# A change to a kernel

A Trainium2 kernel in raw Bass. Each change is traced through the code before it is run; then its result is given, and at the end why.

## The inputs

From the reference program:

~~~python
D_MODEL = 2048
BATCH = 1
SEQ = 256
DEPTH = 1
A_HEADS = 8
A_DQK = 64
A_DV = 2 * A_DQK
B_HEADS = 16
B_GROUPS = 4
B_HPG = B_HEADS // B_GROUPS
B_DH = 64
CMP_LEN = 32
CMP_STRIDE = 16
CMP_HIDDEN = 256
SEL_BLOCK = 64
SEL_TOPN = 16
WINDOW = 512
N_NSA_BRANCH = 3
MEM_TOKENS = 256
M_HEADS = 4
M_DH = 256
REL_BUCKETS = 32
REL_MAX_DIST = 1024
PEER_HEADS = 8
PEER_NKEYS = 128
PEER_DKEY = 256
PEER_TOPK = 16
PEER_EXPERTS = PEER_NKEYS * PEER_NKEYS
N_BRANCH = 3
MIX_W = 1024
IN_WIDTHS = (A_HEADS * 2 * A_DQK, A_HEADS * 2 * A_DQK, A_HEADS * A_DV, B_HEADS * B_DH, N_NSA_BRANCH * 2 * B_GROUPS * B_DH, N_NSA_BRANCH * B_HEADS, M_HEADS * M_DH, N_BRANCH * D_MODEL)
C_IN = sum(IN_WIDTHS)
Q_BLOCK = 128
PEER_CHUNK = 128
LN_EPS = 1e-5
FORCE = 1e9
ALPHA = (2 * DEPTH) ** 0.25
BETA = (8 * DEPTH) ** -0.25
kernel_name = 'hybrid_diffattn_nsa_mem_peer_deepnorm'
_drawn_inputs = setup_inputs
def setup_inputs(seed: int = 0) -> dict:
    key = jax.random.key(seed)
    ks = jax.random.split(key, 20)
    f32 = jnp.float32
    nrm = lambda k, shape, sc: jax.random.normal(k, shape, f32) * sc
    return {
        'x': nrm(ks[0], (BATCH, SEQ, D_MODEL), 1.0),
        'mem': nrm(ks[1], (BATCH, MEM_TOKENS, D_MODEL), 1.0),
        'w_in': nrm(ks[2], (DEPTH, D_MODEL, C_IN), D_MODEL ** -0.5),
        'diff_lambda': nrm(ks[3], (DEPTH, 4, A_DQK), 0.1),
        'diff_subln': 1.0 + nrm(ks[4], (DEPTH, A_DV), 0.02),
        'cmp_pe': nrm(ks[5], (DEPTH, 2, CMP_LEN, B_DH), 0.1),
        'cmp_w1': nrm(ks[6], (DEPTH, 2, CMP_LEN * B_DH, CMP_HIDDEN), (CMP_LEN * B_DH) ** -0.5),
        'cmp_w2': nrm(ks[7], (DEPTH, 2, CMP_HIDDEN, B_DH), CMP_HIDDEN ** -0.5),
        'w_mem_kv': nrm(ks[8], (DEPTH, D_MODEL, 2 * M_HEADS * M_DH), D_MODEL ** -0.5),
        'w_branch': nrm(ks[9], (DEPTH, N_BRANCH, MIX_W, D_MODEL), MIX_W ** -0.5),
        'w_out': nrm(ks[10], (DEPTH, D_MODEL, D_MODEL), BETA * D_MODEL ** -0.5),
        'ln1_g': 1.0 + nrm(ks[11], (DEPTH, D_MODEL), 0.02),
        'ln1_b': nrm(ks[12], (DEPTH, D_MODEL), 0.02),
        'peer_wq': nrm(ks[13], (DEPTH, D_MODEL, PEER_HEADS * PEER_DKEY), D_MODEL ** -0.5),
        'peer_keys': nrm(ks[14], (DEPTH, PEER_HEADS, 2, PEER_NKEYS, PEER_DKEY // 2), (PEER_DKEY // 2) ** -0.5),
        'peer_u': nrm(ks[15], (DEPTH, PEER_EXPERTS, D_MODEL), D_MODEL ** -0.5),
        'peer_v': nrm(ks[16], (DEPTH, PEER_EXPERTS, D_MODEL), BETA),
        'ln2_g': 1.0 + nrm(ks[17], (DEPTH, D_MODEL), 0.02),
        'ln2_b': nrm(ks[18], (DEPTH, D_MODEL), 0.02),
        'rel_bias': nrm(ks[19], (REL_BUCKETS, A_HEADS + B_HEADS), 0.3),
    }
def setup_inputs(seed=0):
    import zlib
    import numpy as np
    out = dict(_drawn_inputs(seed))
    spreads = {}
    factors = {'diff_lambda': 4.764, 'diff_subln': 2.971, 'ln2_g': 2.823, 'ln2_b': 2.841}
    for name, (base, spread) in spreads.items():
        noise = np.random.default_rng([zlib.crc32(name.encode()), seed]).standard_normal(out[name].shape)
        drawn = base * np.exp(spread * noise) if base else spread * noise
        out[name] = jnp.asarray(drawn.astype(out[name].dtype))
    for name, factor in factors.items():
        out[name] = (out[name] * factor).astype(out[name].dtype)
    return out
~~~

## The kernel

This version passes the check below. Parts that the changes do not touch are left out, as marked.

~~~python
import math
from contextlib import ExitStack
import numpy as np
import concourse.bass as bass
from concourse import mybir
F32 = mybir.dt.float32
F32R = mybir.dt.float32r
U32 = mybir.dt.uint32
ALU = mybir.AluOpType
ACT = mybir.ActivationFunctionType
AX = mybir.AxisListType
P = 128
T = 256
NT = T // P
D = 2048
DC = D // P
A_HEADS, A_DQK, A_DV = 8, 64, 128
# ... lines 18 to 20 left out
N_CMP = (T - CMP_LEN) // CMP_STRIDE + 1
M_HEADS, M_DH = 4, 256
BUCKETS, MAX_DIST = 32, 1024
HEADS = A_HEADS + B_HEADS
# ... lines 25 to 29 left out
BETA_LAM = 0.8 - 0.6
# ... lines 31 to 34 left out
RING = 3
# ... lines 36 to 52 left out
        at = BASE[name] + s * PER[name] + k
# ... lines 54 to 71 left out
O_X = O_W + RING * 2 * HW
XW = DC * T
O_MISC = O_X + 2 * XW
O_H = SB - NKEYS * T
O_QK = O_H
# ... lines 77 to 79 left out
O_MV = O_NV + NT * NV_W
O_BIAS = O_MV + NT * 1024
O_OT = O_BIAS + HEADS * T
O_LEFT = O_OT + 24 * T
# ... lines 84 to 91 left out
def build(nc, x, x_t, mem_t, stream, w_gate, tab, buckets_rev, lam, subln, pe_cols, w2,
          keys_t, ln1_g, ln1_b, ln2_g, ln2_b, identity, flip, cmp_mask, iotas, out):
    ctx = ExitStack()
    with ctx:
        def sem(name):
            return ctx.enter_context(nc.semaphore(name))
# ... lines 98 to 102 left out
        f32r_parts = [place("split_ring", F32R, O_W, O_X), place("split_x", F32R, O_X, O_MISC),
                      place("split_mix", F32R, O_QK, O_QK + 2 * 24 * T),
                      place("split_mem", F32R, O_BIAS, O_BIAS + 2 * XW)]
# ... lines 106 to 108 left out
        ps = ctx.enter_context(nc.psum_tensor("ps", [P, 8, 512], F32))
        bias_rows = nc.dram_tensor("bias_rows", [HEADS, 384], F32, kind="Internal")
        x1_dram = nc.dram_tensor("x1_dram", [P, NT * D], F32, kind="Internal")
        def at(off, n, height=P):
            return cut(f32_parts, off, n, height)
# ... lines 114 to 119 left out
        x_hl = split_at(O_X, XW)
        mem_hl = split_at(O_BIAS, XW)
        mem_raw, x_raw = at(O_QK, XW), at(O_QK + XW, XW)
        ot_hl = split_at(O_QK, 24 * T)
# ... lines 124 to 126 left out
        rawp = at(O_RAWP, 2 * B_GROUPS * T).rearrange("p (k g t) -> p k g t", k=2, g=B_GROUPS)
        windows = at(O_NV, 2 * 16 * B_GROUPS * N_CMP).rearrange("p (k l n) -> p k l n", k=2, l=16)
        km = at(O_KM, 8 * T).rearrange("p (c t) -> p c t", c=8)
        nv = at(O_NV, NT * NV_W).rearrange("p (t n) -> p t n", t=NT)
        mv = at(O_MV, NT * 1024).rearrange("p (t n) -> p t n", t=NT)
        bias = at(O_BIAS, HEADS * T).rearrange("p (h k) -> p h k", h=HEADS)
        ot = at(O_OT, 24 * T).rearrange("p (c t) -> p c t", c=24)
        hank_a = at(O_OT, 16 * T)
        hank_b = at(O_OT + 16 * T, 8 * T)
        pc = at(O_OT, NT * 1024).rearrange("p (t c n) -> p t c n", t=NT, c=8)
        pct = at(O_RAWP, 8 * T).rearrange("p (c t) -> p c t", c=8)
        pt = [at(O_LEFT + 512 * i, 512) for i in range(2)]
# ... lines 139 to 145 stand in the diff
        nmx = [at(small + 4 * i, 2) for i in range(3)]
        mxs = [at(small + 12 + 4 * i, 2) for i in range(3)]
        sums = [at(small + 24 + 4 * i, 2) for i in range(3)]
        rec = [at(small + 36 + 4 * i, 2) for i in range(3)]
        lam_sb = at(small + 48, 1)
        lam_tmp = at(small + 49, 4)
        subln_sb = at(small + 53, 1)
        bn = at(small + 56, 48).rearrange("p (t c s) -> p t c s", t=NT, c=4)
        mean_var = at(small + 104, 4).rearrange("p (t s) -> p t s", t=NT)
        rstd = at(small + 108, 2)
        eps_sb = at(small + 110, 1)
# ... lines 157 to 161 left out
        cst = at(m + 2852, 64).rearrange("p (a b) -> p a b", a=4)
        assert m + 2916 <= O_H
        w = O_BIAS + 2 * XW
        wgate_sb = at(w, DC * 48).rearrange("p (c n) -> p c n", c=DC)
        lam_in = at(w + 768, 256)
        tab_sb = at(w + 1024, HEADS, BUCKETS)
        rows_sb = at(w + 1056, 384, HEADS)
        brev_sb = at(w + 1440, T, BUCKETS)
        lam_scratch = at(w + 1696, P)
        assert w + 1824 <= SB
        kbd = at(O_QK + RAW_K * T, 256).rearrange("p (j n) -> p j n", j=2)
# ... lines 173 to 179 stand in the diff
        xn = at(O_KM, NT * D).rearrange("p (t n) -> p t n", t=NT)
        gb = [at(O_KM + NT * D + D * k, D) for k in range(2)]
        pq = at(O_H + 28672, DC * T).rearrange("p (c t) -> p c t", c=DC)
        keys = at(O_H + 26624, DC * NKEYS).rearrange("p (c n) -> p c n", c=DC)
        sc = at(O_H + 20480, NT * D).rearrange("p (t n) -> p t n", t=NT)
        hx = at(O_H, NKEYS * T).rearrange("p (j t) -> p j t", j=NKEYS)
        w = O_H + 24576
        vals = at(w, 256).rearrange("p (h c k) -> p h c k", h=PEER_HEADS, c=2)
        idx_u = at(w + 256, 256).bitcast(U32)
        idx_f = at(w + 512, 256).rearrange("p (h c k) -> p h c k", h=PEER_HEADS, c=2)
        comb = at(w + 768, 256)
# ... lines 191 to 203 left out
        s_ring = [sem(f"chunk_landed_{s}") for s in range(RING)]
        s_xt, s_mem, s_first, s_wg, s_w2 = (sem(n) for n in (
            "x_t_landed", "mem_t_landed", "constants_landed", "gate_weights_landed", "w2_landed"))
        s_small = sem("small_inputs_landed")
        s_hi, s_lo = sem("high_part_ready"), sem("low_part_ready")
        s_half = sem("half_multiplied")
        s_w1 = sem("compression_half_used")
        s_xhi, s_xlo = sem("operand_high_ready"), sem("operand_low_ready")
        s_sthi = sem("staged_high_ready")
        s_xn, s_gb, s_x1s, s_keys, s_x1l, s_gb2, s_out = (sem(n) for n in (
            "x_landed", "ln1_params_landed", "x1_stored", "keys_landed", "x1_reloaded",
            "ln2_params_landed", "out_stored"))
        s_chunk = sem("projection_ready")
        s_evac = sem("projection_evacuated")
        s_vev = sem("values_evacuated")
        s_rows, s_rowc, s_rowd, s_hank, s_flip, s_bias = (sem(n) for n in (
            "bias_rows_ready", "bias_rows_copied", "bias_rows_stored", "hankel_landed",
            "bias_flipped", "bias_copied"))
        s_bg, s_gates = sem("gate_logits_ready"), sem("gates_ready")
        s_win = sem("windows_ready")
        s_raw, s_hid, s_hidc, s_w2mm, s_bd = (sem(n) for n in (
            "raw_paired", "cmp_hidden_ready", "cmp_hidden_copied", "cmp_kv_ready", "cmp_kv_copied"))
        s_cs, s_csx, s_cex, s_cp, s_ct, s_ctc = (sem(n) for n in (
            "cmp_scores_ready", "cmp_scores_shifted", "cmp_exp_done", "cmp_probs_ready",
            "cmp_probs_transposed", "cmp_probs_t_copied"))
        s_sc, s_st1, s_exp, s_p, s_tr, s_ptc, s_pv, s_oev = (sem(n) for n in (
# ... lines 230 to 237 stand in the diff
        s_stage, s_y = sem("weights_staged"), sem("wide_product_ready")
        s_v = sem("vector_chain")
        s_a = sem("scalar_chain")
        s_lnv, s_lnr, s_x1, s_x1t, s_x1tc = (sem(n) for n in (
            "variance_ready", "deviation_ready", "x1_ready", "x1_transposed", "x1_t_copied"))
        s_ps, s_psc, s_tke, s_tkx, s_nat, s_natt, s_pick = (sem(n) for n in (
            "key_scores_ready", "key_scores_copied", "topk_shifted", "topk_exp_done",
            "picks_ready", "picks_transposed", "picks_t_copied"))
        s_hot1, s_hotg, s_hotgp, s_hot2v, s_hot2 = (sem(n) for n in (
            "first_keys_ready", "gated_keys_ready", "gated_keys_0_ready", "even_second_keys_ready", "odd_second_keys_ready"))
        s_dist, s_dsq = sem("key_distances_ready"), sem("squared_distances_ready")
        s_g, s_w = sem("gate_matrix_ready"), sem("expert_weights_ready")
        s_lnv2, s_lnr2, s_fin = sem("variance2_ready"), sem("deviation2_ready"), sem("out_ready")
        maps = [("diff", h, mm, 0) for h in range(A_HEADS) for mm in range(2)]
        maps += [("nsa", c, br, half) for c in range(8) for br in range(2) for half in range(2)]
        maps += [("mem", h, 0, 0) for h in range(M_HEADS)]
        NM = len(maps)
        unit_of, units = {}, []
        for k, (kind, _, b, _) in enumerate(maps):
            if kind != "diff" or b == 1:
                unit_of[k] = len(units)
                units.append(k)
# ... lines 260 to 265 stand in the diff
            full = (n - 1) // RING
            with eng.Fori(0, full) as i:
                for s in range(RING):
                    body(i, s, False)
            for k in range(full * RING, n):
                body(k // RING, k % RING, k == n - 1)
        def lows(eng, todo):
            for x in todo:
                eng.wait_ge(s_hi, x.split)
                w_hi, w_lo = w_hl[x.slot]
                eng.tensor_tensor(w_lo, ring[x.slot], w_hi.bitcast(F32), ALU.subtract).then_inc(s_lo, 1)
        block = ctx.enter_context(nc.Block())
        @block.sync
        def _(sp):
# ... lines 280 to 292 left out
                if h - RING < w1_first:
                    load(h, h % RING, s_lo, h - RING + 1)
                else:
                    load(h, h % RING, s_w1, h - RING + 1 - w1_first)
            assert (W1_END + RING) % RING == 0
            with sp.Fori((W1_END + RING) // RING, HALVES // RING) as i:
                for s in range(RING):
                    load(i * RING + s, s, s_lo, i * RING + (s - RING + 1 - W1_HALVES))
            for t in range(NT):
                sp.wait_ge(s_fin, t + 1)
                sp.dma_start(out[0, t * P:(t + 1) * P, :], x1n[:, t, :]).then_inc(s_out, 16)
# ... lines 304 to 310 stand in the diff
            pool.wait_ge(s_bg, 1)
            pool.wait_ge(s_lam, 1)
            pool.dma_start(hank_a, bass.AP(bias_rows, 0, [[1, P], [384, 16], [1, T]])).then_inc(s_hank, 16)
            pool.dma_start(hank_b, bass.AP(bias_rows, 16 * 384, [[1, P], [384, 8], [1, T]])).then_inc(s_hank, 16)
            pool.wait_ge(s_lo, BASE["cmp_w1"])
# ... lines 316 to 322 stand in the diff
            pool.wait_ge(s_half, BASE["wq"] + RING)
            pool.dma_start(keys, keys_t).then_inc(s_keys, 16)
            pool.wait_ge(s_x1, NT)
            pool.dma_start(x1_dram.ap(), xn.rearrange("p t n -> p (t n)")).then_inc(s_x1s, 16)
            pool.wait_ge(s_lo, Half("u", 0, 0, 1).split)
            def low(i, s, last):
                n = BASE["u"] + 2 + s
                w_hi, w_lo = w_hl[n % RING]
                pool.wait_ge(s_hi, i * RING + (n + 1 - W1_HALVES))
                pool.tensor_tensor(w_lo, ring[n % RING], w_hi.bitcast(F32), ALU.subtract).then_inc(s_lo, 1)
            rolled(pool, POOL_HALVES, low)
            pool.wait_ge(s_pick, 3)
            def keys_part(i, first):
# ... lines 336 to 338 left out
                g = pick_t[:, 2, :][:, bass.ds(i * (HB * HOT), HOT)]
                pool.tensor_tensor(gated[0].rearrange("p (a n) -> p a n", a=HOT),
                                   hot1[0].rearrange("p (a n) -> p a n", a=HOT),
                                   g.unsqueeze(2).to_broadcast([P, HOT, P]), ALU.mult).then_inc(s_hotgp, 1)
                for b in (1, 3):
                    if not first:
                        pool.wait_ge(s_hot2, i * 2 + (b // 2 - 1))
                    keys_of = pick_t[:, 1, :][:, bass.ds(i * (HB * HOT) + b * HOT, HOT)]
                    pool.tensor_tensor(dist[b // 2].rearrange("p (a n) -> p a n", a=HOT),
                                       iota.unsqueeze(1).to_broadcast([P, HOT, P]),
                                       keys_of.unsqueeze(2).to_broadcast([P, HOT, P]),
# ... lines 350 to 355 left out
            pool.dma_start(gb2[0], ln2_g.to_broadcast([P, D])).then_inc(s_gb2, 16)
            pool.dma_start(gb2[1], ln2_b.to_broadcast([P, D])).then_inc(s_gb2, 16)
# ... lines 358 to 360 left out
        def _(act):
            chain = [0]
            def link(ins):
                chain[0] += 1
                ins.then_inc(s_a, 1)
                act.wait_ge(s_a, chain[0])
            act.dma_start(x_raw, x_t).then_inc(s_xt, 16)
            for dst, src in ((ident, identity), (iota, iotas), (flip_sb, flip),
                             (tab_sb, tab), (brev_sb, buckets_rev)):
                act.dma_start(dst, src).then_inc(s_small, 16)
            act.dma_start(wgate_sb, w_gate).then_inc(s_wg, 16)
            for dst, src in ((lam_in, lam.to_broadcast([P, 256])),
                             (subln_sb, subln), (pe_sb, pe_cols), (cmask, cmp_mask)):
                act.dma_start(dst, src).then_inc(s_wg, 16)
            act.wait_ge(s_rows, 1)
            act.activation(rows_sb[:, 0:T], ps[0:HEADS, 7, 0:T], ACT.Copy).then_inc(s_rowc, 1)
# ... lines 377 to 382 left out
            def highs(todo):
                for x in todo:
                    act.wait_ge(s_ring[x.slot], x.landed)
                    act.wait_ge(s_half, x.free)
                    act.activation(w_hl[x.slot][0], ring[x.slot], ACT.Copy).then_inc(s_hi, 1)
            highs(halves("mem_k", 0, 0))
            for raw, pair, landed in ((mem_raw, mem_hl, s_mem), (x_raw, x_hl, s_xt)):
                act.wait_ge(landed, 16)
                for q in range(4):
                    act.activation(pair[0][:, q * 1024:(q + 1) * 1024], raw[:, q * 1024:(q + 1) * 1024],
                                   ACT.Copy).then_inc(s_xhi, 1)
            def evac_t(name, n, dst, scale=1.0, func=ACT.Copy, off=0, bank0=0, to_next=True):
                def body(i, s, last):
                    highs(ahead(name, i, s + off, last and to_next))
                    act.wait_ge(s_half, Half(name, i, s + off, 1).done)
                    act.activation(dst[:, bass.ds(i * (RING * T) + (s + off) * T, T)],
                                   ps[:, bank0 + (EVAC[name] + off + s) % RING, 0:T],
                                   func, scale=scale).then_inc(s_evac, 1)
# ... lines 401 to 403 left out
            def evac_values(name, dst, first, banks):
                act.wait_ge(s_half, BASE[name] + COUNT[name] + RING)
                for n, b in enumerate(banks):
                    t, q = n // (len(banks) // NT), n % (len(banks) // NT)
                    act.activation(dst[:, t, first + 512 * q:first + 512 * (q + 1)], ps[:, b, :],
                                   ACT.Copy).then_inc(s_vev, 1)
# ... lines 410 to 418 left out
            for q in range(12):
                act.wait_ge(s_flip, q + 1)
                act.activation(at(O_BIAS + 512 * q, 512), ps[:, 4 + q % 2, :], ACT.Copy).then_inc(s_bias, 1)
# ... lines 422 to 431 left out
            for g in range(B_GROUPS):
                j, e = g // 2, g % 2
                act.activation(kbd[64 * e:64 * e + 64, j, 64 * e:64 * e + N_CMP],
                               ps[0:64, 5, g * N_CMP:(g + 1) * N_CMP], ACT.Copy)
                last = act.activation(vbd[64 * e:64 * e + N_CMP, j, 64 * e:64 * e + 64],
                                      ps[0:N_CMP, 6, g * 64:(g + 1) * 64], ACT.Copy)
# ... lines 438 to 443 left out
            for q in range(4):
                act.wait_ge(s_ct, q + 1)
                act.activation(at(O_RAWP + 512 * q, 512), ps[:, q, :], ACT.Copy).then_inc(s_ctc, 1)
# ... lines 447 to 449 left out
            def exp(k):
# ... lines 451 to 459 left out
                for t, (dst, src) in enumerate(parts):
                    last = act.activation(dst, src, ACT.Exp, bias=nmx[k % 3][:, t:t + 1],
                                          accum_out=sums[k % 3][:, t:t + 1])
                last.then_inc(s_exp, 1)
            def pt_copy(k):
                u = unit_of[k]
                wid = 512 if maps[k][0] == "mem" else 384
                act.wait_ge(s_tr, u + 1)
                if u >= 2:
                    act.wait_ge(s_pv, u - 1)
                act.activation(pt[u % 2][:, 0:wid], ps[:, 3 + u % 2, 0:wid], ACT.Copy).then_inc(s_ptc, 1)
            def o_copy(k):
                kind, c = maps[k][0], maps[k][1]
                j = job_of[k]
                act.wait_ge(s_pv, unit_of[k] + 1)
                b = 5 + j % 2
                if kind == "mem":
                    act.activation(at(O_OT + (16 + 2 * c) * T, 512), ps[:, b, :], ACT.Copy).then_inc(s_oev, 1)
# ... lines 478 to 483 stand in the diff
                if k in unit_of:
# ... lines 485 to 499 stand in the diff
                    act.wait_ge(s_half, Half("merge", i, 16 * n + s, 1).done)
                    act.wait_ge(s_mul, i * RING + (16 * n + s + 1))
                    b = (16 * n + s) % RING
                    act.activation(gate_t[b], ps[:, b, 0:T], ACT.Sigmoid).then_inc(s_gsig, 1)
                rolled(act, 16, body)
            def wide(name, n, src, off):
                def stage(i, s):
                    act.activation(st_hl(off, s)[0], src[:, bass.ds(i * (RING * T) + s * T, T)],
                                   ACT.Copy).then_inc(s_sthi, 1)
                stage(0, 0)
                def body(i, s, last):
                    if not last:
                        if not isinstance(i, int) or i * RING + s >= 2:
                            act.wait_ge(s_half, i * (2 * RING) + (BASE[name] + RING + 2 * (s - 1)))
# ... lines 514 to 520 stand in the diff
            for q in range(8):
                act.wait_ge(s_x1t, q + 1)
                act.activation(x_hl[0][:, 512 * q:512 * q + 512], ps[:, q % 4, :], ACT.Copy).then_inc(s_xhi, 1)
            evac_t("wq", 16, at(O_H + 28672, DC * T), bank0=3)
            for q in range(8):
                act.wait_ge(s_ps, q + 1)
                act.activation(at(O_H + 20480 + 512 * q, 512), ps[:, (0, 1, 2, 6)[q % 4], :], ACT.Copy).then_inc(s_psc, 1)
            act.wait_ge(s_x1s, 16)
            evac_t("u", 64, at(O_H, NKEYS * T), func=ACT.Gelu_apprx_tanh, bank0=3, to_next=False)
            act.wait_ge(s_tke, 1)
            act.activation(nat[:, :, 2, :], nat[:, :, 2, :], ACT.Exp).then_inc(s_tkx, 1)
            act.wait_ge(s_nat, 1)
            evac_t("u", 64, at(O_H, NKEYS * T), func=ACT.Gelu_apprx_tanh, off=64, bank0=3)
            for q in range(3):
                act.wait_ge(s_natt, q + 1)
                act.activation(pick_t[:, q, :], ps[:, q, 0:T], ACT.Copy).then_inc(s_pick, 1)
            act.wait_ge(s_pick, 3)
            def gate(i, b, first):
# ... lines 539 to 545 left out
                for a in range(HOT):
                    g = pick_t[:, 2, :][:, bass.ds(i * (HB * HOT) + (b * HOT + a), 1)]
                    last = act.activation(gated[b][:, a * P:(a + 1) * P], hot1[b][:, a * P:(a + 1) * P],
                                          ACT.Copy, scale=g)
                last.then_inc(s_hotg, 1)
                if b % 2:
                    act.wait_ge(s_dsq, i * 2 + (b // 2 + 1))
                    act.activation(hot2[b], d, ACT.Relu, bias=1.0, scale=-1.0).then_inc(s_hot2, 1)
# ... lines 554 to 561 left out
            act.activation(rstd, mean_var[:, :, 1], ACT.Sqrt, bias=eps_sb).then_inc(s_lnr2, 1)
        @block.tensor
        def _(pe):
# ... lines 565 to 604 left out
            pe.wait_ge(s_xlo, 4)
# ... lines 606 to 615 left out
            pe.wait_ge(s_xlo, 8)
            columns_stationary("q", 16, x_hl, 0)
            columns_stationary("q_mem", 8, x_hl, 0)
            columns_stationary("k", 16, x_hl, 0)
# ... lines 620 to 661 left out
            tokens_stationary("v_diff", x_hl, (4, 5, 6, 7))
            pe.wait_ge(s_cp, 1)
            for c in range(8):
                for t in range(NT):
                    last = pe.transpose(ps[:, c // 2, (c % 2) * T + t * P:(c % 2) * T + (t + 1) * P],
                                        pc[:, t, c, :], ident)
# ... lines 668 to 688 left out
            def transposes(k):
# ... lines 690 to 698 left out
                for a, z in pairs:
                    last = pe.transpose(ps[:, b, z:z + P], e[:, a:a + P], ident)
                last.then_inc(s_tr, 1)
            def mix(k):
# ... lines 703 to 706 left out
                if j >= 2:
                    pe.wait_ge(s_oev, j - 1)
# ... lines 709 to 729 left out
                                     stop=br == 1, skip_group_check=True)
                last.then_inc(s_pv, 1)
            pe.wait_ge(s_ctc, 4)
            tokens_stationary("v_nsa", x_hl, (0, 1))
            pe.wait_ge(s_vev, 4 + 4 + 2)
            scores(0)
            scores(1)
            for k in range(NM + 1):
                if k + 2 < NM:
                    scores(k + 2)
                if k in unit_of:
# ... lines 741 to 757 stand in the diff
                        x = Half("merge", i, 16 * n + s, k)
                        pe.wait_ge(s_lo, x.split)
                        if k == 0:
                            pe.wait_ge(s_gsig, i * RING + (16 * n + s + 1))
                        if k == 2:
                            pe.wait_ge(s_mul, i * RING + (16 * n + s + 1))
                        w = by_chunk(w_hl[x.slot], 8)
                        for c in range(8):
                            mov = o_c if k == 2 else x_c
                            cc = 8 * n + c if k == 2 else 8 * k + c
                            end = product(ps[:, (RING if k == 2 else 0) + b, 0:T], [a[:, c, :] for a in w],
# ... lines 769 to 790 left out
                for s in range(RING):
                    step(0, s, s == 0, False)
                full = (n - 1) // RING
                with pe.Fori(1, full) as i:
                    for s in range(RING):
                        step(i, s, False, False)
                for m_ in range(full * RING, n):
                    step(m_ // RING, m_ % RING, False, m_ == n - 1)
            pe.wait_ge(s_mul, RING + 48)
            pe.wait_ge(s_gsig, RING + 48)
            wide("w_out", 16, 0, O_QK)
# ... lines 802 to 814 stand in the diff
            for t in range(NT):
                for c in range(DC):
                    q = t * 4 + c // 4
                    if q >= 4 and c % 4 == 0:
                        pe.wait_ge(s_psc, q - 3)
                    last = pe.matmul(ps[:, (0, 1, 2, 6)[q % 4], (c % 4) * P:(c % 4 + 1) * P], pq[:, c, t * P:(t + 1) * P],
                                     keys[:, c, :], start=True, stop=True)
                    if c % 4 == 3:
                        last.then_inc(s_ps, 1)
            columns_stationary("u", NKEYS, x_hl, 3)
            pe.wait_ge(s_psc, 8)
            pe.wait_ge(s_nat, 1)
            for k in range(3):
                for t in range(NT):
                    last = pe.transpose(ps[:, k, t * P:(t + 1) * P], nat[:, t, k, :], ident)
# ... lines 830 to 844 left out
        def _(dve):
            chain = [0]
            def link(ins):
                chain[0] += 1
                ins.then_inc(s_v, 1)
                dve.wait_ge(s_v, chain[0])
            dve.sem_inc(s_mul, RING)
# ... lines 852 to 855 left out
            for n in range(2):
                last = dve.tensor_tensor_reduce(lam_scratch[:, n * 64:(n + 1) * 64], lam_in[:, n * 128:n * 128 + 64],
                                                lam_in[:, n * 128 + 64:n * 128 + 128], 1.0, 0.0,
                                                ALU.mult, ALU.add, lam_tmp[:, n:n + 1])
# ... lines 860 to 862 left out
            def low_of(pair, raw, a, z, count):
                dve.wait_ge(s_xhi, count)
                dve.tensor_tensor(pair[1][:, a:z], raw, pair[0][:, a:z].bitcast(F32),
                                  ALU.subtract).then_inc(s_xlo, 1)
            lows(dve, halves("mem_k", 0, 0))
            for m_, (raw, pair) in enumerate(((mem_raw, mem_hl), (x_raw, x_hl))):
                for q in range(4):
                    low_of(pair, raw[:, q * 1024:(q + 1) * 1024], q * 1024, (q + 1) * 1024, 4 * m_ + q + 1)
# ... lines 871 to 874 left out
                for g in range(B_GROUPS):
                    c, h0 = (RAW_K, RAW_V)[kv] + g // 2, 64 * (g % 2)
                    dve.tensor_copy(rawp[0:64, kv, g, :], qk[h0:h0 + 64, c, :])
                    last = dve.tensor_copy(rawp[64:128, kv, g, 0:T - 1], qk[h0:h0 + 64, c, 1:T])
            last.then_inc(s_raw, 1)
            dve.wait_ge(s_raw, 1)
            for kv in range(2):
                for g in range(B_GROUPS):
                    raw = bass.AP(rawp.tensor, rawp[:, kv, g, 0:1].offset,
                                  [list(rawp.ap[0]), [2, 16], [CMP_STRIDE, N_CMP]])
                    dst = windows[:, kv, :, g * N_CMP:(g + 1) * N_CMP]
# ... lines 886 to 891 stand in the diff
            dve.wait_ge(s_cs, 1)
            for t in range(NT):
                dst = pc[:, t, :, :].rearrange("p c n -> p (c n)")
                for q in range(2):
                    link(dve.tensor_copy(dst[:, q * 512:(q + 1) * 512], ps[:, 2 * t + q, :]))
            for t in range(NT):
                v = pc[:, t, :, :].rearrange("p c (e n) -> p (c e) n", e=2)
                real = v[:, :, 0:N_CMP]
                add_m = cmask[:, 0, t, :].unsqueeze(1).to_broadcast([P, 16, N_CMP])
                link(dve.tensor_scalar(real, real, B_DH ** 0.0, None, ALU.mult))
                link(dve.tensor_tensor(real, real, add_m, ALU.add))
                link(dve.tensor_reduce(cst[:, t, :], real, AX.X, ALU.max))
                ins = dve.tensor_tensor(real, real, cst[:, t, :].unsqueeze(2).to_broadcast([P, 16, N_CMP]),
# ... lines 905 to 911 left out
            for t in range(NT):
# ... lines 913 to 915 left out
                link(dve.tensor_tensor(real, real, cmask[:, 1, t, :].unsqueeze(1).to_broadcast([P, 16, N_CMP]),
                                       ALU.mult))
                link(dve.tensor_reduce(cst[:, 2 + t, :], real, AX.X, ALU.add))
                link(dve.tensor_scalar(cst[:, 2 + t, :], cst[:, 2 + t, :], 1e-30, None, ALU.max))
                link(dve.reciprocal(cst[:, 2 + t, :], cst[:, 2 + t, :]))
                for j in range(2):
                    g4 = gates[:, t, 8 * j:8 * j + 8].rearrange("p (e i) -> p i e", e=2)
                    r4 = cst[:, 2 + t, 8 * j:8 * j + 8].rearrange("p (i e) -> p i e", e=2)
                    link(dve.tensor_tensor(r4, r4, g4, ALU.mult))
                ins = dve.tensor_tensor(real, real, cst[:, 2 + t, :].unsqueeze(2).to_broadcast([P, 16, N_CMP]),
                                        ALU.mult)
# ... lines 927 to 933 left out
            def stage1(k):
# ... lines 935 to 945 left out
                hb = head_of(k) + (0 if kind == "diff" else A_HEADS)
                if k == 0:
                    dve.wait_ge(s_bias, 12)
                dve.tensor_tensor_reduce(e[:, 0:P], ps[:, b, 0:P], bias[:, hb, P:T], 1.0, NEG, ALU.add,
                                         ALU.max, mxs[b][:, 0:1])
                link(dve.tensor_tensor_reduce(e[:, P:3 * P], ps[:, b, P:3 * P], bias[:, hb, :], 1.0, NEG,
                                              ALU.add, ALU.max, mxs[b][:, 1:2]))
                dve.tensor_scalar(nmx[b], mxs[b], -1.0, None, ALU.mult).then_inc(s_st1, 1)
            def stage2(k):
# ... lines 955 to 957 left out
                link(dve.reciprocal(rec[b], sums[b]))
                if kind == "nsa":
                    col = (br + 1) * B_HEADS + head_of(k)
                    link(dve.tensor_tensor(rec[b], rec[b], gates[:, :, col], ALU.mult))
                cut = [(0, T), (T, 2 * T)] if kind == "mem" else [(0, P), (P, 3 * P)]
                if kind != "diff":
                    for t, (a, z) in enumerate(cut):
                        last = dve.tensor_scalar(e[:, a:z], e[:, a:z], rec[b][:, t:t + 1], None, ALU.mult)
                    last.then_inc(s_p, 1)
                elif br == 0:
                    for t, (a, z) in enumerate(cut):
                        ins = dve.tensor_scalar(e[:, a:z], e[:, a:z], rec[b][:, t:t + 1], None, ALU.mult)
                    link(ins)
                else:
                    link(dve.tensor_scalar(rec[b], rec[b], lam_sb, -1.0, ALU.mult, ALU.mult))
                    e0 = ee[(k - 1) % 3]
                    for t, (a, z) in enumerate(cut):
                        last = dve.scalar_tensor_tensor(e[:, a:z], e[:, a:z], rec[b][:, t:t + 1], e0[:, a:z],
                                                        ALU.mult, ALU.add)
# ... lines 977 to 1010 stand in the diff
                    hi, lo = st_hl(off, s)
                    dve.wait_ge(s_sthi, i * RING + (staged + s + 1))
                    dve.tensor_tensor(lo, src[:, bass.ds(i * (RING * T) + s * T, T)], hi.bitcast(F32),
                                      ALU.subtract).then_inc(s_stage, 1)
                stage(0, 0)
                def body(i, s, last):
                    if not last:
# ... lines 1018 to 1024 stand in the diff
                dve.wait_ge(s_res, 16)
                for t in range(NT):
                    for q in range(4):
                        part = res[:, t, q * 512:(q + 1) * 512]
                        ins = dve.scalar_tensor_tensor(part, part, ALPHA, ps[:, 4 * t + q, :], ALU.mult, ALU.add)
                link(ins)
                for t in range(NT):
                    for q in range(4):
                        ins = dve.bn_stats(bn[:, t, q, :], res[:, t, q * 512:(q + 1) * 512])
                link(ins)
                for t in range(NT):
                    ins = dve.bn_aggr(mean_var[:, t, :], bn[:, t, :, :].rearrange("p c s -> p (c s)"))
                ins.then_inc(s_var, 1)
                dve.wait_ge(s_root, 1)
                link(dve.reciprocal(rstd, rstd))
                dve.wait_ge(s_params, 32)
                for t in range(NT):
                    row = res[:, t, :]
                    link(dve.tensor_scalar(row, row, mean_var[:, t, 0:1], rstd[:, t:t + 1],
                                           ALU.subtract, ALU.mult))
                    link(dve.tensor_tensor(row, row, params[0], ALU.mult))
                    dve.tensor_tensor(row, row, params[1], ALU.add).then_inc(s_done, 1)
# ... lines 1047 to 1053 stand in the diff
            for t in range(NT):
                dve.wait_ge(s_psc, 4 * (t + 1))
                idx = idx_u.rearrange("p (h c k) -> p h c k", h=PEER_HEADS, c=2)
                for h in range(PEER_HEADS):
                    for c in range(2):
                        src = sc[:, t, (2 * h + c) * P:(2 * h + c + 1) * P]
                        link(dve.max(vals[:, h, c, 0:8], src))
                        dve.max_index(idx[:, h, c, 0:8], vals[:, h, c, 0:8], src)
                        link(dve.match_replace(seg, vals[:, h, c, 0:8], src, BIG))
                        link(dve.max(vals[:, h, c, 8:16], seg))
                        link(dve.max_index(idx[:, h, c, 8:16], vals[:, h, c, 8:16], seg))
                posv = pos_u
                for h in range(PEER_HEADS):
                    cv = comb.rearrange("p (a b) -> p a b", a=TOPK)
                    link(dve.tensor_tensor(cv, vals[:, h, 0, :].unsqueeze(2).to_broadcast([P, TOPK, TOPK]),
                                           vals[:, h, 1, :].unsqueeze(1).to_broadcast([P, TOPK, TOPK]), ALU.add))
# ... lines 1070 to 1077 left out
                for c in range(2):
# ... lines 1079 to 1084 left out
                    link(dve.tensor_tensor(wv, pab_f.unsqueeze(2).to_broadcast([P, PICKS, TOPK]),
                                           ones16.unsqueeze(1).to_broadcast([P, PICKS, TOPK]), ALU.is_equal))
                    w4 = work.rearrange("p (h k a) -> p h k a", h=PEER_HEADS, k=TOPK)
                    link(dve.tensor_tensor(w4, w4, idx_f[:, :, c, :].unsqueeze(2)
                                           .to_broadcast([P, PEER_HEADS, TOPK, TOPK]), ALU.mult))
                    link(dve.tensor_reduce(nat[:, t, c, :], wv, AX.X, ALU.add))
                f3 = fin.rearrange("p (h k) -> p h k", h=PEER_HEADS)
                ins = dve.tensor_tensor(nat[:, t, 2, :].rearrange("p (h k) -> p h k", h=PEER_HEADS), f3,
                                        f3[:, :, 0:1].to_broadcast([P, PEER_HEADS, TOPK]), ALU.subtract)
# ... lines 1094 to 1098 left out
            for t in range(NT):
                g3 = nat[:, t, 2, :].rearrange("p (h k) -> p h k", h=PEER_HEADS)
                link(dve.tensor_reduce(den[:, t * 8:t * 8 + 8], g3, AX.X, ALU.add))
                link(dve.reciprocal(den[:, t * 8:t * 8 + 8], den[:, t * 8:t * 8 + 8]))
                ins = dve.tensor_tensor(g3, g3, den[:, t * 8:t * 8 + 8].unsqueeze(2)
                                        .to_broadcast([P, PEER_HEADS, TOPK]), ALU.mult)
# ... lines 1105 to 1109 left out
            def one_hots(dst, k, i, b):
                keys_of = pick_t[:, k, :][:, bass.ds(i * (HB * HOT) + b * HOT, HOT)]
                return dve.tensor_tensor(dst.rearrange("p (a n) -> p a n", a=HOT),
                                         iota.unsqueeze(1).to_broadcast([P, HOT, P]),
                                         keys_of.unsqueeze(2).to_broadcast([P, HOT, P]), ALU.is_equal)
# ... lines 1115 to 1122 left out
            def weigh(i, b):
                dve.wait_ge(s_g, i * HB + (b + 1))
                part = hx[:, :, bass.ds(i * (HB * HOT) + b * HOT, HOT)].rearrange("p j a -> p a j")
                dve.tensor_tensor(part, ps[:, b, :].rearrange("p (a j) -> p a j", a=HOT), part,
                                  ALU.mult).then_inc(s_w, 1)
# ... lines 1128 to 1197 left out
~~~

## The check

Each version is built for the chip and then run in the instruction-level simulator with its race detector on. The run must end, and the outputs must be finite and agree with the reference within bounds. A version can fail by a data race, a semaphore race, a deadlock, NaN or inf, wrong values, a read of memory that it has not written, or a refusal by the build. The simulator fills memory that was never written with NaN and refuses most reads of bytes that still belong to an earlier tile. The race detector takes semaphore waits and drains, with what follows from them, as order. Queue order serves between TensorE's matmuls and transposes, except in the row-tile case below; on another engine it does not order a compute instruction's write after an earlier compute instruction's read, whatever the distance. It also counts as data races, when nothing orders them, two engines on one PSUM bank and 32-partition quadrant, reads included; two matmuls from different row tiles of one tiling mode into one bank and quadrant; and two Pool instructions in which different Q7 cores both read or both write the same 16 partitions, the cores being counted from each operand's start partition. A wait on an engine's compute instruction covers its earlier compute instructions. Most reads of SBUF or PSUM bytes last written under another tensor's name are refused, padding included.

## Change 1, to the kernel above

~~~diff
--- before.py
+++ after.py
@@ -139,7 +139,7 @@
         ee = [at(O_MISC + 816 + 512 * i, 512) for i in range(3)]
         m = O_MISC
         ident = at(m, P)
-        ones = at(m + 128, P)
+        strip = at(m + 128, 2 * A_HEADS - 1)
         iota = at(m + 256, P)
         gates = at(m + 384, NT * 48).rearrange("p (t n) -> p t n", t=NT)
         small = m + 480
@@ -173,7 +173,10 @@
         vbd = at(O_QK + RAW_K * T + 256, 256).rearrange("p (j n) -> p j n", j=2)
         def st_hl(off, s):
             return split_at(off + 2 * T * (s % RING), T)
-        rms = at(O_BIAS + 2048, 2048)
+        squares = at(O_BIAS, A_HEADS * T)
+        rows_of = at(O_BIAS, A_HEADS * P, A_HEADS).rearrange("p (h n) -> p h n", h=A_HEADS)
+        root = at(O_BIAS + A_HEADS * P, T, A_HEADS)
+        root_inv = at(O_BIAS + A_HEADS * P + T, T, A_HEADS)
         yt_flat = at(O_OT, DC * T)
         gate_t = [at(O_OT + 4096 + 256 * i, T) for i in range(RING)]
         prod_t = [at(O_OT + 4096 + 256 * (RING + i), T) for i in range(RING)]
@@ -230,8 +233,9 @@
             "scores_ready", "scores_biased", "exp_done", "probs_ready", "probs_transposed",
             "probs_t_copied", "values_mixed", "mixed_copied"))
         s_lam, s_lame = sem("lambda_sums_ready"), sem("lambda_exp_done")
-        s_sq, s_ss, s_rt, s_da = (sem(n) for n in (
-            "squares_ready", "square_sums_ready", "rms_root_ready", "diff_heads_scaled"))
+        s_sq, s_ss, s_rt, s_ri, s_rb, s_da = (sem(n) for n in (
+            "squares_ready", "square_sums_ready", "rms_root_ready", "rms_inverse_ready",
+            "rms_broadcast_ready", "diff_heads_scaled"))
         s_gmm, s_umm, s_gsig, s_mul, s_yacc = (sem(n) for n in (
             "merge_logits_ready", "branch_up_ready", "merge_gate_ready", "gated_product_ready",
             "gated_sum_ready"))
@@ -260,6 +264,7 @@
         jobs = [k for k, (kind, _, b, half) in enumerate(maps)
                 if kind == "mem" or (kind == "diff" and b == 1) or (kind == "nsa" and b == 1 and half == 1)]
         job_of = {k: j for j, k in enumerate(jobs)}
+        RMS = 4 * 5
         def job_at(k):
             return next(j for j, last in enumerate(jobs) if last >= k)
         def rolled(eng, n, body):
@@ -304,7 +309,9 @@
             sp.wait_ge(s_out, NT * 16)
         @block.gpsimd
         def _(pool):
-            pool.memset(ones, 1.0)
+            pool.memset(strip[:, 0:A_HEADS - 1], 0.0)
+            pool.memset(strip[:, A_HEADS - 1:A_HEADS], 1.0)
+            pool.memset(strip[:, A_HEADS:2 * A_HEADS - 1], 0.0)
             pool.memset(eps_sb, LN_EPS).then_inc(s_first, 1)
             pool.wait_ge(s_rowd, 16)
             pool.wait_ge(s_half, BASE["q"] + RING)
@@ -316,7 +323,12 @@
             lows(pool, halves("v_diff", 0, 0))
             for name, n in (("v_diff", 16), ("v_nsa", 8)):
                 rolled(pool, n, lambda i, s, last: lows(pool, ahead(name, i, s, last)))
-            pool.wait_ge(s_da, 1)
+            for p in range(4):
+                pool.wait_ge(s_oev, 2 * (p + 1))
+                pool.tensor_tensor(squares[:, 512 * p:512 * (p + 1)], at(O_OT + 512 * p, 512),
+                                   at(O_OT + 512 * p, 512), ALU.mult).then_inc(s_sq, 1)
+            pool.wait_ge(s_oev, len(jobs))
+            pool.wait_ge(s_da, 4)
             pool.dma_start(xn, x.rearrange("b (t p) n -> p (b t) n", p=P)).then_inc(s_xn, 16)
             pool.dma_start(gb[0], ln1_g.to_broadcast([P, D])).then_inc(s_gb, 16)
             pool.dma_start(gb[1], ln1_b.to_broadcast([P, D])).then_inc(s_gb, 16)
@@ -478,6 +490,9 @@
                 else:
                     first = 0 if kind == "diff" else 8
                     act.activation(ot[:, first + c, :], ps[:, b, 0:T], ACT.Copy).then_inc(s_oev, 1)
+            def branch_high(p):
+                act.activation(ot_hl[0][:, 512 * p:512 * (p + 1)], at(O_OT + 512 * p, 512),
+                               ACT.Copy).then_inc(s_xhi, 1)
             for k in range(-1, NM + 1):
                 if k + 1 < NM:
                     exp(k + 1)
@@ -485,15 +500,20 @@
                     pt_copy(k)
                 if k - 1 in job_of:
                     o_copy(k - 1)
-            act.wait_ge(s_ss, 1)
-            for q in range(4):
-                last = act.activation(rms[:, 512 * q:512 * q + 512], ps[:, q, :], ACT.Sqrt,
-                                      bias=eps_sb, scale=1.0 / A_DV)
-            last.then_inc(s_rt, 1)
-            act.wait_ge(s_da, 1)
-            for q in range(3):
-                act.activation(ot_hl[0][:, q * 2048:(q + 1) * 2048], at(O_OT + q * 2048, 2048),
-                               ACT.Copy).then_inc(s_xhi, 1)
+                if k == RMS + 1:
+                    act.wait_ge(s_ss, 1)
+                    act.activation(root, ps[0:A_HEADS, 7, 0:T], ACT.Sqrt, bias=eps_sb[0:A_HEADS],
+                                   scale=1.0 / A_DV).then_inc(s_rt, 1)
+                p = k - (RMS + 7)
+                if 0 <= p < 4:
+                    act.wait_ge(s_da, p + 1)
+                    branch_high(p)
+                if k in (NM - 2, NM - 1):
+                    for p in (4, 5) if k == NM - 2 else (6, 7):
+                        branch_high(p)
+            for p in range(8, 12):
+                branch_high(p)
+            act.wait_ge(s_xlo, 8 + 12)
             for n in range(3):
                 def body(i, s, last):
                     highs(ahead("merge", i, 16 * n + s, last and n == 2))
@@ -514,7 +534,7 @@
                         stage(i, s + 1)
                     highs(ahead(name, i, s, last))
                 rolled(act, n, body)
-            act.wait_ge(s_yacc, 48)
+            act.wait_ge(s_yacc, 32)
             wide("w_out", 16, yt_flat, O_QK)
             act.wait_ge(s_lnv, 1)
             act.activation(rstd, mean_var[:, :, 1], ACT.Sqrt, bias=eps_sb).then_inc(s_lnr, 1)
@@ -741,17 +761,25 @@
                     transposes(k)
                 if k - 1 in unit_of:
                     mix(k - 1)
-            for h in range(A_HEADS):
-                if h == 0:
-                    pe.wait_ge(s_sq, 1)
-                last = pe.matmul(ps[:, h // 2, (h % 2) * T:(h % 2 + 1) * T], ones,
-                                 at(O_BIAS + h * T, T), start=True, stop=True)
-            last.then_inc(s_ss, 1)
-            pe.wait_ge(s_da, 1)
+                if k == RMS:
+                    pe.wait_ge(s_sq, 4)
+                    for h in range(A_HEADS):
+                        last = pe.matmul(ps[0:A_HEADS, 7, 0:T], strip[:, A_HEADS - 1 - h:2 * A_HEADS - 1 - h],
+                                         squares[:, h * T:(h + 1) * T], start=h == 0, stop=h == A_HEADS - 1)
+                    last.then_inc(s_ss, 1)
+                p = k - (RMS + 4)
+                if 0 <= p < 4:
+                    pe.wait_ge(s_ri, 1)
+                    if p:
+                        pe.wait_ge(s_da, p)
+                    for e in range(2):
+                        last = pe.matmul(ps[:, 7, e * T:(e + 1) * T], rows_of[:, 2 * p + e, :], root_inv,
+                                         start=True, stop=True)
+                    last.then_inc(s_rb, 1)
             pe.wait_ge(s_oev, len(jobs))
-            pe.wait_ge(s_xlo, 8 + 3)
             x_c, o_c = by_chunk(x_hl), by_chunk(ot_hl, 24)
             for n in range(3):
+                pe.wait_ge(s_xlo, 8 + 4 * (n + 1))
                 def body(i, s, last):
                     b = (16 * n + s) % RING
                     for k in range(3):
@@ -802,13 +830,13 @@
             pe.wait_ge(s_x1, NT)
             for c in range(DC):
                 if c >= 8 and c % 2 == 0:
-                    pe.wait_ge(s_xlo, 11 + c // 2 - 3)
+                    pe.wait_ge(s_xlo, 20 + c // 2 - 3)
                 for t in range(NT):
                     last = pe.transpose(ps[:, (c // 2) % 4, (c % 2) * T + t * P:(c % 2) * T + (t + 1) * P],
                                         xn[:, t, c * P:(c + 1) * P], ident)
                 if c % 2:
                     last.then_inc(s_x1t, 1)
-            pe.wait_ge(s_xlo, 11 + 8)
+            pe.wait_ge(s_xlo, 20 + 8)
             columns_stationary("wq", 16, x_hl, 3)
             pe.wait_ge(s_evac, RING + EVAC["u"])
             pe.wait_ge(s_keys, 16)
@@ -886,6 +914,7 @@
                     dve.tensor_tensor(dst, raw, pe_sb[:, kv, :].unsqueeze(2).to_broadcast([P, 16, N_CMP]),
                                       ALU.add).then_inc(s_win, 1)
             dve.memset(at(O_QK + RAW_K * T, 512), 0.0).then_inc(s_bd, 1)
+            dve.tensor_scalar(subln_sb, subln_sb, 1.0 - BETA_LAM, None, ALU.mult)
             dve.wait_ge(s_lame, 1)
             link(dve.tensor_tensor(lam_sb, lam_tmp[:, 2:3], lam_tmp[:, 3:4], ALU.subtract))
             link(dve.tensor_scalar(lam_sb, lam_sb, BETA_LAM, None, ALU.add))
@@ -977,34 +1006,44 @@
                     last.then_inc(s_p, 1)
             dve.wait_ge(s_ctc, 4)
             stage1(0)
+            def branch_low(p):
+                low_of(ot_hl, at(O_OT + 512 * p, 512), 512 * p, 512 * (p + 1), 8 + p + 1)
             for k in range(NM):
                 if k + 1 < NM:
                     stage1(k + 1)
                 stage2(k)
-            dve.wait_ge(s_oev, len(jobs))
-            o_a = at(O_OT, A_HEADS * T)
-            dve.tensor_tensor(at(O_BIAS, A_HEADS * T), o_a, o_a, ALU.mult).then_inc(s_sq, 1)
-            dve.wait_ge(s_rt, 1)
-            link(dve.reciprocal(rms, rms))
-            link(dve.tensor_tensor(o_a, o_a, rms, ALU.mult))
-            dve.tensor_scalar(o_a, o_a, subln_sb, 1.0 - BETA_LAM, ALU.mult, ALU.mult).then_inc(s_da, 1)
-            for q in range(3):
-                low_of(ot_hl, at(O_OT + q * 2048, 2048), q * 2048, (q + 1) * 2048, 8 + q + 1)
-            dve.wait_ge(s_xlo, 8 + 3)
+                if k == RMS + 2:
+                    dve.wait_ge(s_ss, 1)
+                    dve.tensor_copy(rows_of, ident[0:A_HEADS, 0:A_HEADS].unsqueeze(2)
+                                    .to_broadcast([A_HEADS, A_HEADS, P]))
+                    dve.wait_ge(s_rt, 1)
+                    dve.reciprocal(root_inv, root).then_inc(s_ri, 1)
+                p = k - (RMS + 5)
+                if 0 <= p < 4:
+                    dve.wait_ge(s_rb, p + 1)
+                    o2 = at(O_OT + 512 * p, 512)
+                    dve.scalar_tensor_tensor(o2, o2, subln_sb, ps[:, 7, :], ALU.mult, ALU.mult).then_inc(s_da, 1)
+                p = k - (RMS + 8)
+                if 0 <= p < 4:
+                    branch_low(p)
+            for p in range(4, 12):
+                branch_low(p)
+            dve.wait_ge(s_xlo, 8 + 12)
             dve.wait_ge(s_lo, Half("merge", 0, 0, 2).split)
-            link(dve.memset(yt_flat, 0.0))
             for n in range(3):
                 def body(i, s, last):
                     b = (16 * n + s) % RING
                     lows(dve, ahead("merge", i, 16 * n + s, last and n == 2))
                     dve.wait_ge(s_half, Half("merge", i, 16 * n + s, 2).done)
                     dve.wait_ge(s_gsig, i * RING + (16 * n + s + 1 + RING))
-                    dve.tensor_tensor(prod_t[b], ps[:, RING + b, 0:T], gate_t[b], ALU.mult).then_inc(s_mul, 1)
-                    dve.wait_ge(s_mul, i * RING + (16 * n + s + 1 + RING))
+                    dst = yt_flat[:, bass.ds(i * (RING * T) + s * T, T)]
+                    dve.tensor_tensor(prod_t[b] if n else dst, ps[:, RING + b, 0:T], gate_t[b],
+                                      ALU.mult).then_inc(s_mul, 1)
                     if n:
-                        dve.wait_ge(s_yacc, i * RING + (16 * (n - 1) + s + 1))
-                    dst = yt_flat[:, bass.ds(i * (RING * T) + s * T, T)]
-                    dve.tensor_tensor(dst, dst, prod_t[b], ALU.add).then_inc(s_yacc, 1)
+                        dve.wait_ge(s_mul, i * RING + (16 * n + s + 1 + RING))
+                        if n == 2:
+                            dve.wait_ge(s_yacc, i * RING + (s + 1))
+                        dve.tensor_tensor(dst, dst, prod_t[b], ALU.add).then_inc(s_yacc, 1)
                 rolled(dve, 16, body)
             def wide(name, n, src, off, staged):
                 def stage(i, s):
@@ -1018,7 +1057,7 @@
                         stage(i, s + 1)
                     lows(dve, ahead(name, i, s, last))
                 rolled(dve, n, body)
-            dve.wait_ge(s_yacc, 48)
+            dve.wait_ge(s_yacc, 32)
             wide("w_out", 16, yt_flat, O_QK, 0)
             def norm(base, res, params, s_params, s_var, s_root, s_done, s_res):
                 dve.wait_ge(s_half, base + RING)
@@ -1047,7 +1086,7 @@
             norm(BASE["wq"], xn, gb, s_gb, s_lnv, s_lnr, s_x1, s_xn)
             for q in range(8):
                 dve.wait_ge(s_x1t, q + 1)
-                low_of(x_hl, ps[:, q % 4, :], 512 * q, 512 * q + 512, 11 + q + 1)
+                low_of(x_hl, ps[:, q % 4, :], 512 * q, 512 * q + 512, 20 + q + 1)
             lows_of("wq", 16)
             BIG = -3e38
             ones16 = iota[:, 0:TOPK]
~~~

### Trace

1. Hunks in order.
 - `ones` becomes `strip` (15 columns at m+128, below `iota` at m+256).
 - `rms` becomes `squares`, `rows_of`, `root`, `root_inv`, all at O_BIAS.
 - New semaphores `s_ri`, `s_rb`; `RMS = 20`.
 - Pool: three memsets into `strip`; four squarings behind `s_oev`; waits `s_oev` 20 and `s_da` 4 before the `xn` load.
 - ACT: `branch_high(p)`, 512 columns each, inside and after the attention loop; root at k=21; `s_xlo` 20 before the merge; `s_yacc` 32.
 - PE: sums at k=20 and broadcasts at k=24..27 in bank 7; `s_xlo` wait per n; 11 becomes 20.
 - DVE: `subln_sb` prescaled; inverse at k=22; scaling at k=25..28; `branch_low`; merge without memset.

2. Map numbers. Diff maps are k=0..15, nsa 16..47, mem 48..51, so NM=52. Jobs: diff 0..7 (map 2h+1), nsa 8..15 (map 19+4c), mem 16..19. `s_oev` therefore ends at 20.

3. Does `squares` overwrite live bias? Piece p covers columns 512p, the bias of heads 2p and 2p+1. It waits for `s_oev` 2(p+1), which means map 4p+3 has been mixed and copied, after its `stage1`. Nsa maps use `hb` of 8 and more, from O_BIAS+2048 on. Piece p reads exactly the `ot` chunks those two jobs wrote. The bias reads are finished.

4. Sum of squares. `strip[:, 7-h:15-h]` puts the single 1 (index 7) at column h, so row h of `ps[0:8, 7, 0:256]` receives head h; start is at h=0 and stop at h=7. The `s_sq` wait also covers the earlier pool memsets of `strip`. Bank 7 held earlier values, and `pe.wait_ge(s_vev, 4 + 4 + 2)` stands before the loop; scores use `mxs[b]`-style banks up to 2, `pt_copy` 3 and 4, `o_copy` 5 and 6. Bank 7 is free.

5. Inverse and broadcast. ACT writes `root` after `s_ss`. DVE writes `rows_of` after `s_ss` and `root_inv` after `s_rt`. All three overlay `squares`, whose PE reads `s_ss` ends. `rows_of[p,h,n]` is 1 for p=h, so its matmul gives head h's inverse on all 128 partitions. Broadcast p=0 waits for `s_ri`, which follows ACT's read of bank 7; p=1..3 wait for `s_da` p, so DVE's bank 7 read precedes the next write. The scaling instruction has one PSUM tensor, legal on VectorE. `subln_sb` carries 0.8 already: the product matches the old one. Its prescale follows reads of `lam_in` and `pe_sb`, landed on the same `s_wg`; the wait is among left-out lines.

6. Could the interleaving deadlock? PE at 20 needs `s_oev` 8, from ACT at 16. ACT at 21 needs PE at 20. DVE at 22 needs ACT at 21. PE at 24 needs DVE at 22. DVE 25+p needs PE 24+p; PE 25 (p=1) needs `s_da` 1 from DVE 25, whose `stage1(26)` uses scores issued at PE 24. ACT 27+p needs DVE 25+p; DVE 28+p needs ACT 27+p, and ACT 27 needs only DVE through 27. Every edge points backwards or to an already issued instruction.

7. Counts. `s_xhi` is 8 after mem and x, 20 after twelve pieces. DVE asks 8+p+1 in the same order, 0..11. The merge asks 12, 16, 20 for chunks 8n..8n+7. After that x1 uses 20+q+1, and PE 20+c//2-3 and 28. All agree.

8. Do early `ot_hl` writes destroy live `qk`? Pieces 0..3 high take qk chunks 0..7, low chunks 24..31. By the projection order (16, 8, 16) these look like diff queries and keys, finished at map 15, but the exact chunk table is in left-out lines. Pieces 4..7 high come at k=50, after `exp(51)`, hence after all scores. Low pieces 8..11 follow `s_xhi` 17, which follows ACT's last `o_copy` wait on `s_pv`.

9. Merge. For n=0 the product goes straight to `dst`; for n=1 the own `s_mul` wait covers that write before the add; n=2 adds a wait on `s_yacc`. `prod_t[b]` is rewritten three chunks later, after a `s_mul` wait that follows the previous reading add. `s_yacc` totals 32. `gate_t` overlays `ot` chunks 16..18, and ACT waits for `s_xlo` 20 first. `yt_flat` follows DVE's own `s_xlo` 20 wait.

10. Who orders ACT's new reads of `ot`? Formerly `act.wait_ge(s_da, 1)` stood before them, and DVE had waited `s_oev` of all jobs. That wait is gone for p≥4. Both writer (`o_copy`) and reader (`branch_high`) are ACT instructions.
 - p=4..7 at k=50, 51: `o_copy(49)` in iteration 50 waits for mix(49), j=17, and `pe.wait_ge(s_oev, j - 1)` gives 16. Jobs 0..15 are complete, so chunks 8..15 are ordered.
 - p=8..11 after the loop: the last wait is in `o_copy(51)` for mix(51), j=19, so `s_oev` 18, jobs 0..17. That covers p=8 and 9 (chunks 16..19).
 - p=10 reads columns 5120..5632, written by `o_copy(50)`, job 18; p=11 reads 5632..6144, written by `o_copy(51)`, job 19. No ACT wait on `s_oev` 19 or 20, or on anything following them, lies between. The `act.wait_ge(s_xlo, 8 + 12)` comes afterwards.

11. Does queue order on ACT close this? Three `branch_high` instructions separate p=11 from the next older `o_copy(51)`. The checker takes waits and drains as order, and grants queue order only to TensorE. On the chip, the Trainium skill's VectorE page reports a same-engine read after write going stale without a semaphore, cured there by one intervening VectorE instruction; it also reports back-to-back ACTIVATEs overlapping by about 93 ns on its ScalarE page. It states no completion rule for ScalarE that would close a distance of four. The kernel itself uses `act.wait_ge(s_pick, 3)` before reading its own `pick_t` writes.

12. Weighing. Arithmetic, counts, banks and waits of the new normalisation hold. The one open access is `branch_high(10)` and `branch_high(11)` reading `o_copy(50)` and `o_copy(51)` output on ACT with no semaphore between; values would most likely still be right, so the forecast is a reported data race, with doubt as to whether the distance is accepted.

Verdict before the run: it fails with a data race (chance of passing: 40 in 100).

### Result

The version failed with a data race.

~~~text
RaceCondition: Single-core race (core 0)
READ(main_52) without proper synchronization with prior op WRITE(main_52) which is Activation instruction #424, but this READ is only synchronized with Activation instructions through #423.
Prior Instruction I-1252 : ACT Activation wait:S[values_mixed]>=43 out=[dt.float32@main_52_set+30720:[[32768, 128], [1, 512]]] in=[dt.float32@ps_set+2560:[[4096, 128], [1, 512]], 0, 1, 0] func=ActivationFunctionType.Copy  update:S[mixed_copied]++1
Current Instruction I-1259 : ACT Activation out=[dt.float32r@split_mix_55_set+5120:[[12288, 128], [1, 512]]] in=[dt.float32@main_52_set+30720:[[32768, 128], [1, 512]], 0, 1, 0] func=ActivationFunctionType.Copy  update:S[operand_high_ready]++1
~~~

## Trying a fix

Step 10 found this fault. I-1252 waits `values_mixed` 43, so it is `o_copy(50)`; I-1259, writing `split_mix` at 5120, is `branch_high(10)`. The repair must order copies #424 and after before the last high parts: one ACT wait for `s_oev` 20, which also mends `branch_high(11)`.

~~~diff
--- before.py
+++ after.py
@@ -512,4 +512,5 @@
                     for p in (4, 5) if k == NM - 2 else (6, 7):
                         branch_high(p)
+            act.wait_ge(s_oev, len(jobs))
             for p in range(8, 12):
                 branch_high(p)
~~~

The wait for `s_oev` 20 stands after `o_copy(51)` in ACT's stream, so all twenty increments are already issued and it cannot deadlock. It covers the reads of pieces 10 and 11; pieces 4 to 7 already follow `s_oev` 16. No count changes. The remaining risk is a second fault behind the first, in the merge without its memset or in an overlay that rests on left-out lines; the printed waits there look sufficient. Chance of passing: 87 in 100.

The patched version passed the check.

The passing run confirms that the added ACT wait closes the fault in the simulator; the patched version was not run on a chip. The patch cures it and keeps the interleaved normalisation. It orders slightly more than it must: pieces 8 and 9, already ordered by `s_oev` 18, now also wait for `o_copy(51)`. Piece 11, never named by a message, is mended by the same line, and the printed lines show no further place.

## Why change 1 failed

The check's rule decides: on ScalarE only a wait, a drain or what follows from them orders a read after that engine's own write. Before the change `act.wait_ge(s_da, 1)` gave that order, because DVE had waited `s_oev` for `len(jobs)` before scaling.

On a chip, unclear (not run): the VectorE page measures stale same-engine reads for consecutive instructions; here five ACTIVATEs stand between for piece 10 and three for piece 11.

The trace in hindsight. The trace's forecast was right, and step 10 decided it.
Step 8 is false in "Pieces 4..7 high come at k=50": 4 and 5 come at k=50, 6 and 7 at k=51. Its conclusion stands, since both follow `exp(51)`.
Steps 5 and 8 rested partly on left-out lines (the `s_wg` wait, the qk chunk table). The failing run settles step 11's doubt: even five ACT instructions in between give no order to the checker. The patched version leaves those left-out lines alone and passes, which answers the doubts of steps 5 and 8 for the simulator only.

To carry over. When a change removes a wait before an engine other than TensorE reads what it wrote itself, check for each piece, down to the last, that some wait or drain between the write and the read, or what follows from one, still covers the write.
